# A change to a kernel

A Trainium2 kernel in raw Bass. Each change is traced through the code before it is run; then its result is given, and at the end why.

## The inputs

From the reference program:

~~~python
D_MODEL = 2048
BATCH = 1
SEQ = 256
DEPTH = 1
CHUNK = 64
Q_BLOCK = 128
HEAD_DIM = 64
N_HEADS_DIFF = D_MODEL // (4 * HEAD_DIM)
N_HEADS_SB = D_MODEL // (4 * HEAD_DIM)
N_HEADS_CH = D_MODEL // (4 * HEAD_DIM)
DIFF_WIDTH = N_HEADS_DIFF * 2 * HEAD_DIM
SB_WIDTH = N_HEADS_SB * HEAD_DIM
CH_WIDTH = N_HEADS_CH * HEAD_DIM
MIX_WIDTH = DIFF_WIDTH + SB_WIDTH + CH_WIDTH
QKV_WIDTH = 3 * MIX_WIDTH
LEFT_CHUNKS = 8
BAND = (LEFT_CHUNKS + 1) * CHUNK
MAX_REL = 128
N_REL = (CHUNK - 1) + MAX_REL + 1
D_FF = 5632
CONV_WIDTH = 3
NORM_EPS = 1e-6
SUBLN_EPS = 1e-5
ROPE_THETA = 500000.0
N_MEM = 256
EPS = 1e-6
MLA_HEADS = 8
MLA_NOPE = 128
MLA_ROPE = 64
MLA_V = 128
MLA_Q_LORA = 512
MLA_KV_LORA = 256
DSA_HEADS = 8
DSA_HEAD_DIM = 128
DSA_ROT = DSA_HEAD_DIM // 4
IDX_HEADS = 16
IDX_DIM = 64
IDX_ROT = IDX_DIM // 4
TOPK_MAX = 256
X_HEADS = 4
X_HEAD_DIM = 128
D_FF_2 = 4 * D_MODEL
MIX_WIDTH_2 = MLA_HEADS * MLA_V + DSA_HEADS * DSA_HEAD_DIM
D_IN = int(sum(IN_SPLITS))
def setup_inputs(seed=0):
    out = dict(first_inputs(seed))
    for name, value in second_inputs(seed + 1).items():
        if name != "x":
            out[name + "_2"] = value
    return out
def setup_inputs(seed=0):
    import zlib
    import numpy as np
    out = dict(_drawn_inputs(seed))
    spreads = {}
    factors = {'lambda_q2': 8.0,
     'conv_b': 3.6,
     'g_mix_2': 2.753,
     'g_cq_2': 8.0,
     'g_ckv_2': 8.0,
     'g_cross_2': 8.0,
     'g_mem_2': 8.0,
     'g_mlp_2': 9.619,
     'g_final_2': 7.873}
    for name, (base, spread) in spreads.items():
        noise = np.random.default_rng([zlib.crc32(name.encode()), seed]).standard_normal(out[name].shape)
        drawn = base * np.exp(spread * noise) if base else spread * noise
        out[name] = jnp.asarray(drawn.astype(out[name].dtype))
    for name, factor in factors.items():
        out[name] = (out[name] * factor).astype(out[name].dtype)
    return out
~~~

## The kernel

This version passes the check below. Parts that the changes do not touch are left out, as marked.

~~~python
from contextlib import ExitStack
import numpy as np
import concourse.bass as bass
from concourse import mybir
F32 = mybir.dt.float32
F32R = mybir.dt.float32r
I32 = mybir.dt.int32
ALU = mybir.AluOpType
ACT = mybir.ActivationFunctionType
AX_X = mybir.AxisListType.X
P = 128
TOK = 256
TT = TOK // P
D = 2048
DK = D // P
CHUNK = 64
# ... lines 17 to 19 left out
NH = 8
MIX = 2048
N_REL = 192
IDX_HEADS = 16
TOPK = 64
NEG = -1.0e30
TAKEN = -3.0e38
PHASE = 16
TURNED_COLS = 256
# ... lines 29 to 35 left out
EXPS = "natural_log_exp_and_others"
# ... lines 37 to 77 left out
        self.stage, self.source, self.kind, self.part = stage, source, kind, part
        self.kts, self.k0, self.first, self.width, self.fresh = kts, k0, first, width, fresh
# ... lines 80 to 86 left out
    def add(stage, source, kind, parts, kts, k0=0, width=STRAIGHT_COLS):
# ... lines 88 to 140 left out
ROPED0 = {"k_idx": 0, "k_r": 12, "q_idx": 24, "q_r": 36, "q_d": 48, "k_d": 60}
HEADS_NORMED = {"diff": 3, "sb": 5, "band": 7}
def build_program(nc, dram, out_dram):
# ... lines 144 to 162 left out
        elif g.stage in ADDING:
# ... lines 164 to 171 left out
    with ctx:
        def sbuf(name, shape, dt=F32, scope=ctx):
# ... lines 174 to 182 left out
        consts = sbuf("consts", [P, n_const])
        gains = sbuf("gains", [P, n_gain])
# ... lines 185 to 192 left out
        rel = sbuf("rel", [P, NH, TOK], F32, scope)
# ... lines 194 to 218 left out
        staging = sbuf("staging", [P, TT, 1024], F32, scope)
# ... lines 220 to 249 left out
        mT = sbuf("mT", [P, DK, 2, TOK], F32R, scope)
        memT = sbuf("memT", [P, DK, TOK], F32, scope)
# ... lines 252 to 254 left out
        mem = sbuf("mem", [P, TT, D], F32, scope)
# ... lines 256 to 262 left out
        token_rows = {"attn": row_attn, "ffn": row_ffn, "mem": row_mem, "cross": row_cross, "mlp": row_mlp}
        x_turned = y1[:, :, :].rearrange("p t d -> p (t d)").rearrange("p (k c) -> p k c", k=DK)
# ... lines 265 to 267 left out
        def const(name):
            a, b = const_at[name]
            return consts[:, a:b]
        def gain(name, k):
            a = gain_at[name][0]
            return gains[:, a + k:a + k + 1]
        def unit_source(u):
            g = groups[group_of[u]]
            k = u - g.first + (g.k0 // 2 if g.kind == "straight" else 0)
            return dram[g.source][g.part, k].rearrange("p k c -> p (k c)")
        unit_cols = [unit_source(u).shape[1] for u in range(n_units)]
# ... lines 279 to 289 left out
        def token_stat(col):
            return stats[:, col:col + 1]
# ... lines 292 to 297 left out
        def straight_in(stage):
# ... lines 299 to 301 left out
            both = {"q_rope": cT, "v_mla": cT[:, 4:6], "vx": mT, "out_early": mixedT}.get(stage, xT)
# ... lines 303 to 318 left out
        def copied_out(stage, part, t):
            if stage == "tail":
                return tail[:, t, :]
            dst, first = {"v": (v1, 0), "c_q": (c_q, 8), "q_idx": (staging, 0), "q_rope": (q_rope, 0),
                          "v_mla": (v_m, 0), "q_d": (staging, 2), "k_d": (staging, 4), "v_d": (v_d, 6),
# ... lines 324 to 326 left out
        def copied_scale(stage, t):
            if stage == "v":
                return token_stat(t)
            if stage in ("tail", "c_q", "q_idx", "q_d", "k_d", "v_d"):
                return token_stat(TT + t)
            return token_stat(2 + t) if stage == "vx" else 1.0
        def junk_of(stage, part, t):
            if stage in ("attn", "o_late"):
                return (v1 if stage == "attn" else y1)[:, t, part * 512:(part + 1) * 512]
            if stage == "out_late":
                return (a3_pT if t else a3_p)[:, part]
            if stage == "ox":
                return mem[:, t, part * 512:(part + 1) * 512]
# ... lines 340 to 360 left out
        def head_mask(family, t):
            m0 = token_tile(t)[1]
            return const("blocked")[:, m0:m0 + token_tile(t)[0]] if family == "mla" else index_of[t]
# ... lines 364 to 370 left out
        def tensor_program(e):
            done = [0]
            def input_landed(g, u):
                kt = g.k0 + (u - g.first + 1) * g.per - 1
                if g.stage.startswith("down1"):
                    e.wait_ge(s["act_lo1_done"], kt // 2 + 1)
                elif g.stage.startswith("down2"):
                    e.wait_ge(s["act_lo2_done"], kt // 2 + 1)
                else:
                    if g.stage == "qk":
                        e.wait_ge(s["x_lo"], kt + 1)
                    if g.stage == "kx":
# ... lines 383 to 389 stand in the diff
                        e.wait_ge(s["turned_lo"], 2 * (TURNED0[burst] + kt // 2 + 1))
            def product(u, c):
                g, out = groups[group_of[u]], group_banks(group_of[u])[c]
                cols, slot = unit_cols[u], u % SPLIT_SLOTS
                w_hi, w_lo = hi_w[:, slot, 0:cols], lo_w[:, slot, 0:cols]
# ... lines 395 to 400 stand in the diff
                    e.matmul(out[:, 0:g.width], in_hi[:, at, rows], w_lo[:, cols_k], start=False, stop=False)
                    last = e.matmul(out[:, 0:g.width], in_lo[:, at, rows], w_hi[:, cols_k],
                                    start=False, stop=(kt == g.kts - 1))
# ... lines 404 to 406 left out
            def high_products(u):
# ... lines 408 to 410 left out
                for c in range(2):
                    for k in range(g.per):
                        kt, at = (u - g.first) * g.per + k, k * TURNED_COLS + c * P
                        last = e.matmul(pair[c][:, :], hi_w[:, slot, at:at + P],
                                        both[:, kt].rearrange("p h t -> p (h t)"), start=(kt == 0),
                                        stop=(kt == g.kts - 1), skip_group_check=True)
                    if low_first(u):
                        last.then_inc(s["w_used"], 1)
            def low_products(u):
# ... lines 420 to 422 left out
                for c in range(2):
                    for k in range(g.per):
                        kt, at = (u - g.first) * g.per + k, k * TURNED_COLS + c * P
                        last = e.matmul(pair[c][:, 0:TOK], lo_w[:, slot, at:at + P], both[:, kt, 0, :],
                                        start=False, stop=(kt == g.kts - 1), skip_group_check=True)
# ... lines 428 to 436 left out
            def units(n):
                for u in range(done[0], done[0] + n):
                    g = groups[group_of[u]]
                    if g.kind != "turned":
                        e.wait_ge(s["w_lo"], u + 1)
                    if u == g.first and group_of[u] >= 2:
                        name, count = bank_out[group_of[u] - 2]
                        e.wait_ge(s[name], count)
                    if g.fresh:
                        input_landed(g, u)
                    if g.kind == "turned":
                        turned_products(u)
                        continue
                    for c in range(2):
                        product(u, c)
                done[0] += n
# ... lines 453 to 459 left out
            def turn(burst, src, first, n):
                for pair in range(first, first + n):
# ... lines 462 to 465 left out
                    for k in range(2):
                        for t in range(TT):
                            kt = 2 * pair + k
                            last = e.transpose(bank[:, k * TOK + t * P:k * TOK + (t + 1) * P],
                                               src[:, t, kt * P:(kt + 1) * P], const("ident"))
                    last.then_inc(s["turned_pe"], 1)
            def turn_x(burst, piece):
                if burst == "mix":
                    e.wait_ge(s["x_gained"], 2 * (piece + 1))
                else:
                    e.wait_ge(s["x_added"], add_count[{"ffn": "o_late", "cross": "out_late", "mlp": "ox"}[burst], piece])
                turn(burst, x, 2 * piece, 2)
            def spread_row(name, pairs):
# ... lines 479 to 481 left out
                e.matmul(banks[4][:, 0:TOK], const("ones"), token_rows[name][:, :],
                         start=True, stop=True).then_inc(s["row_spread"], 1)
            def turn_tiles(burst, src, tiles):
                for pair in range((tiles + 1) // 2):
# ... lines 486 to 488 left out
                    for tile in range(2 * pair, min(2 * pair + 2, tiles)):
                        for t in range(TT):
                            j = tile - 2 * pair
                            last = e.transpose(banks[4 + p % 4][:, j * TOK + t * P:j * TOK + (t + 1) * P],
                                               src[:, t, tile * P:(tile + 1) * P], const("ident"))
# ... lines 494 to 506 left out
            def diff_turn(i):
# ... lines 508 to 512 left out
                for k in range(W // P):
                    last = e.transpose(banks[6][:, k * P:(k + 1) * P], p[:, k * P:(k + 1) * P], const("ident"))
# ... lines 515 to 526 left out
            def sb_scores(tile):
                e.wait_ge(s["rowed"], max(row_count["qk", 20 + tile], row_count["qk", 16 + tile]))
                if tile == 0:
                    e.wait_ge(s["diff_maxed"], 4 * NH)
                else:
                    e.wait_ge(s["sb_lin"], 6 * tile - 1)
                for half in range(2):
                    rows, bank = slice(64 * half, 64 * half + 64), banks[4 + half]
# ... lines 535 to 538 left out
            def sb_suffix(h):
# ... lines 540 to 543 left out
                else:
                    e.wait_ge(s["diff_pT"], 2 * NH)
                e.matmul(bank[:, 0:TOK], const("after"), l[:, 0:TOK], start=True, stop=True, skip_group_check=True)
                e.matmul(bank[:, P:TOK], const("ones"), l[:, TOK:SBW], start=False, stop=True, skip_group_check=True)
                e.matmul(bank[:, TOK:SBW], const("after"), l[:, TOK:SBW], start=False, stop=True,
                         skip_group_check=True).then_inc(s["sb_suffixed"], 1)
            def sb_values(h):
# ... lines 551 to 554 left out
                else:
                    e.wait_ge(s["copied"], copy_count["v", 2])
                    e.wait_ge(s["diff_valued"], 4 * NH)
# ... lines 558 to 561 left out
            def band_scores(tile):
# ... lines 563 to 567 left out
                for half in range(2):
                    rows = slice(64 * half, 64 * half + 64)
                    for t in range(TT):
                        e.matmul(banks[4 + half][:, key_cols(t)], qkT[rows, 24 + tile, t * P:(t + 1) * P],
                                 qkT[rows, 28 + tile, 0:token_tile(t)[0]], start=True, stop=True,
                                 skip_group_check=True).then_inc(s["band_scored"], 1)
            def band_turn(i):
# ... lines 575 to 578 left out
                for k in range(W // P):
                    last = e.transpose(banks[6][:, k * P:(k + 1) * P], p[:, k * P:(k + 1) * P], const("ident"))
# ... lines 581 to 601 left out
            def idx_scores(h):
# ... lines 603 to 606 left out
                for t in range(TT):
                    for half in range(2):
                        rows = slice(64 * half, 64 * half + 64)
                        last = e.matmul(banks[4 + (h + half) % 4][:, key_cols(t)],
# ... lines 611 to 614 left out
            def mla_scores(tile):
# ... lines 616 to 620 left out
                for half in range(2):
                    for t in range(TT):
                        tokens, h = slice(t * P, (t + 1) * P), 2 * tile + half
                        e.matmul(banks[4 + half][:, key_cols(t)], q_nT[:, h, tokens], k_nT[:, h, 0:token_tile(t)[0]],
                                 start=(t == 0), stop=False, skip_group_check=True)
                for half in range(2):
                    rows = slice(64 * half, 64 * half + 64)
                    for t in range(TT):
                        tokens = slice(t * P, (t + 1) * P)
                        last = e.matmul(banks[4 + half][:, key_cols(t)], q_rT[rows, tile, tokens],
# ... lines 631 to 652 left out
            def head_turn(family, h):
# ... lines 654 to 659 left out
                tiles = (0, 2, 1, 3) if family == "cross" else (0, 1, 2)
                for at, tile in enumerate(tiles):
                    last = e.transpose(banks[6][:, at * P:(at + 1) * P], p[:, tile * P:(tile + 1) * P], const("ident"))
# ... lines 663 to 717 left out
            for step in range(NH + 3):
                if step >= 3:
                    sb_values(step - 3)
                if 2 <= step < NH + 2:
                    sb_suffix(step - 2)
                units((2, 2, 3, 3, 2, 3, 2, 3, 2, 3, 3)[step])
                if step < NH and step % 2 == 0:
                    sb_scores(step // 2)
            units(1)
            e.wait_ge(s["sb_valued"], 3 * NH)
# ... lines 728 to 736 left out
            turn("y1", y1, 6, 2)
            units(1 + 3)
            for piece in range(3):
# ... lines 740 to 748 stand in the diff
            e.wait_ge(s["row_copied"], 2)
            for piece in range(3):
# ... lines 751 to 764 left out
            e.wait_ge(s["tiled"], TILED0["q_idx"])
# ... lines 766 to 771 left out
            e.wait_ge(s["roped"], ROPED0["q_idx"] + 12)
            turn_tiles("q_idx", staging, 8)
            for h in range(0, IDX_HEADS, 2):
# ... lines 775 to 778 left out
            e.wait_ge(s["roped"], ROPED0["q_r"] + 12)
            e.wait_ge(s["idx_relued"], IDX_HEADS)
            turn_tiles("q_r", q_rope, 4)
            units(8 + 5 + 3)
            e.wait_ge(s["roped"], ROPED0["q_d"] + 12)
            turn_tiles("q_d", staging, 8)
            attend("mla", MLA_FILL)
            units(1)
            e.wait_ge(s["mla_lo"], 8)
            e.wait_ge(s["roped"], ROPED0["k_d"] + 12)
            turn_tiles("k_d", staging, 8)
# ... lines 790 to 792 left out
            e.wait_ge(s["dsa_lo"], 8)
# ... lines 794 to 802 left out
            spread_row("mem", TURNED0["mlp"])
# ... lines 804 to 822 left out
            units(2)
            for piece in range(3):
# ... lines 825 to 833 stand in the diff
        def scalar_program(e):
            done = [0]
# ... lines 836 to 844 left out
            def square_sum(src, col, junk):
# ... lines 846 to 848 left out
                e.activation(junk, src, ACT.Square, accum_out=token_stat(col)).then_inc(s["x_squared"], 1)
# ... lines 850 to 889 left out
            def straight_group(g, n):
                for t in range(TT):
# ... lines 892 to 895 left out
                    if g.stage not in ADDING:
                        out = copied_out(g.stage, g.part, t)
                        e.wait_ge(s["w_used"], 2 * g.last + 1 + t)
                        if g.stage == "q_d":
                            e.wait_ge(s["tiled_pe"], TILED0["q_idx"] + 4)
# ... lines 901 to 906 left out
                        if g.stage == "vx":
                            e.wait_ge(s["root_post"], 4 * (ROOT["mem"] + 1))
                        e.activation(out, group_banks(n)[t][:, 0:g.width], ACT.Copy,
                                     scale=copied_scale(g.stage, t)).then_inc(s["copied"], 1)
                    elif g.stage in ("o_late", "out_late", "ox"):
# ... lines 912 to 921 left out
            def units(n):
                for u in range(done[0], done[0] + n):
                    split_hi(u + SPLIT_SLOTS - 1)
                    if u in out_at:
                        g = groups[out_at[u]]
                        (turned_group if g.kind == "turned" else straight_group)(g, out_at[u])
                done[0] += n
# ... lines 929 to 931 left out
            def turn_hi(burst, gain_name, dst, first, n, dst0=0):
                for pair in range(first, first + n):
                    p = TURNED0[burst] + pair
                    e.wait_ge(s["turned_pe"], p + 1)
                    for k in range(2):
                        kt = 2 * pair + k
                        scale = gain(gain_name, kt) if gain_name else 1.0
                        e.activation(dst[:, dst0 + kt, 0, :], banks[4 + p % 4][:, k * TOK:(k + 1) * TOK], ACT.Copy,
# ... lines 940 to 942 left out
            def rms_squares(name, src, dst, col):
                for t in range(TT):
                    e.activation(dst[:, t, :], src[:, t, :], ACT.Square,
                                 accum_out=token_stat(col + t)).then_inc(s["rms_squared"], 1)
            def turn_tiles(burst, tiles, dst, scale=1.0):
                for pair in range((tiles + 1) // 2):
                    p, w = TILED0[burst] + pair, min(2, tiles - 2 * pair)
# ... lines 950 to 953 left out
            def fine_exp(quarters, rest, out, event):
                e.activation(out, quarters, ACT.Exp, bias=const("eighth"), scale=0.25).then_inc(s[event], 1)
                e.activation(rest, rest, ACT.Exp, bias=const("less_eighth"),
                             scale=0.25).then_inc(s[event], 1)
            def diff_values(i):
# ... lines 959 to 963 left out
                e.activation(banks[7][:, TOK:TOK + P], banks[7][:, 0:P], ACT.Square, scale=scale,
                             accum_out=head_ss(0, t, h)).then_inc(s["diff_valued"], 1)
# ... lines 966 to 975 left out
            def diff_dist(h):
                if h >= 2:
                    e.wait_ge(s["diff_maxed"], 4 * (h - 1))
                e.activation(scaled_dist[:, h % 2, :], const("dist"), ACT.Copy,
                             scale=4 * 2.0 ** -(h + 1)).then_inc(s["diff_dist"], 1)
            def sb_values(h):
# ... lines 982 to 985 left out
                for t in range(TT):
                    e.activation(banks[7][:, TOK + t * HD:TOK + (t + 1) * HD], banks[7][:, t * HD:(t + 1) * HD],
                                 ACT.Square, accum_out=head_ss(1, t, h)).then_inc(s["sb_valued"], 1)
            def sb_ln(h):
                l = a1_s[:, h % 3, 0:SBW]
                if h == 0:
                    e.wait_ge(s["diff_combined"], 10 * NH)
# ... lines 993 to 999 left out
                e.activation(l, l, ACT.Ln, bias=const("one")).then_inc(s["sb_ln"], 1)
# ... lines 1001 to 1004 left out
            def band_valued(i):
# ... lines 1006 to 1009 left out
                e.activation(banks[7][:, TOK:TOK + HD], banks[7][:, 0:HD], ACT.Square, scale=scale,
                             accum_out=head_ss(2, t, h)).then_inc(s["band_valued"], 1)
# ... lines 1012 to 1031 left out
            def head_exp(family, h):
# ... lines 1033 to 1035 left out
                for t in range(TT):
                    keys = head_rows(family, t)
                    e.wait_ge(s[f"{family}_soft"], h + 1 if family == "cross" else 2 * h + t + 1)
                    if family == "cross":
                        e.activation(p[:, keys], banks[4 + h % 2][:, keys], ACT.Exp, bias=small[:, t:t + 1],
                                     accum_out=small[:, 2 + t:3 + t]).then_inc(s["cross_exped"], 1)
                    else:
                        e.activation(p[:, keys], sc[:, keys], ACT.Exp, bias=small[:, t:t + 1], scale=-1.0,
                                     accum_out=small[:, 2 + t:3 + t]).then_inc(s[f"{family}_exped"], 1)
# ... lines 1045 to 1066 left out
            def turned_hi(dst, src, gain_name, piece):
                for kt in range(4 * piece, 4 * piece + 4):
                    e.activation(dst[:, kt, 0, :], src[:, kt, :], ACT.Copy,
                                 scale=gain(gain_name, kt)).then_inc(s["x_hi" if gain_name == "attn" else "mem_hi"], 1)
            def x_hi(piece):
                e.wait_ge(s[f"xT_landed{piece}"], 16)
                turned_hi(xT, x_turned, "attn", piece)
            def x_squares(t):
# ... lines 1075 to 1082 stand in the diff
            split_hi(0)
            x_hi(1)
            split_hi(1)
# ... lines 1086 to 1088 left out
            units(2)
            x_squares(0)
            units(2)
# ... lines 1092 to 1103 stand in the diff
                if 3 <= step < 19:
                    diff_turn(step - 3)
                if 2 <= step < 18:
# ... lines 1107 to 1112 left out
            e.preload_act_table_set(EXPS)
            for step in range(NH + 3):
                if step >= 3:
                    sb_values(step - 3)
                if 1 <= step < NH + 1:
                    sb_ln(step - 1)
                if 2 <= step < NH + 2:
# ... lines 1120 to 1129 left out
            e.preload_act_table_set(EXPS)
# ... lines 1131 to 1134 left out
            units(3)
            e.wait_ge(s["w_used"], 2 * (last_unit["o_early"] + 1))
            for piece in range(3):
# ... lines 1138 to 1147 stand in the diff
            units(6)
            e.wait_ge(s["w_used"], 2 * (last_unit["down1_1"] + 1))
            for piece in range(3):
# ... lines 1151 to 1162 left out
            rms_squares("ckv", c_kv, low_kv, 4)
# ... lines 1164 to 1170 left out
            rms_squares("cq", c_q, low_q, 6)
            root("cq", stats[:, 6:6 + TT], TT)
            units(3)
            turn_hi("cq", "cq", cT, 0, 2)
# ... lines 1175 to 1182 stand in the diff
                e.activation(idx_buffer(h), banks[4 + h % 4][:, 0:3 * P], ACT.Relu,
                             scale=64 ** -0.5).then_inc(s["idx_relued"], 1)
            units(1 + 3)
# ... lines 1186 to 1188 left out
            e.preload_act_table_set(EXPS)
# ... lines 1190 to 1196 left out
            e.preload_act_table_set(ROOTS)
            e.wait_ge(s["w_used"], 2 * (last_unit["out_early"] + 1))
            e.wait_ge(s["memT_landed"], 16)
            for piece in range(4):
                turned_hi(mT, memT, "mem", piece)
                units(1)
# ... lines 1203 to 1211 stand in the diff
            units(2)
            turn_x("cross", 3)
            root("cross", stats[:, 0:TT], TT)
            units(2 + 8 + 3)
            e.preload_act_table_set(EXPS)
# ... lines 1217 to 1231 left out
            e.preload_act_table_set(ROOTS)
            units(2)
            for piece in range(3):
# ... lines 1235 to 1244 stand in the diff
            units(n_units - done[0])
            for t in range(TT):
                square_of(groups[-1], t)
                e.wait_ge(s["x_squared"], squares[0])
                e.wait_ge(s["root_pre"], ROOT_PRE[ROOT[f"final{t}"]])
                e.activation(token_stat(64), token_stat(SUMS + 4 * t + 3), ACT.Sqrt, bias=token_stat(141),
# ... lines 1251 to 1254 left out
                e.activation(x[:, t, cols], x[:, t, cols], ACT.Copy,
                             scale=token_stat(t)).then_inc(s["final_scaled"], 1)
            e.wait_ge(s["final_scaled"], TT)
            e.dma_start(out_dram[P:TOK, 1024:], x[:, 1, 1024:]).then_inc(s["stored"], 16)
        def vector_program(e):
# ... lines 1260 to 1322 left out
            def add_straight(g, n, t):
# ... lines 1324 to 1328 left out
                if g.stage == "out_early":
# ... lines 1330 to 1340 left out
            def units(n):
                for u in range(done[0], done[0] + n):
                    split_lo(u + SPLIT_SLOTS - 1)
                    if u in out_at:
                        g = groups[out_at[u]]
                        (turned_group if g.kind == "turned" else straight_group)(g, out_at[u])
                done[0] += n
# ... lines 1348 to 1350 left out
            def mean_plus_eps(view, n, eps):
                root_step(e.tensor_scalar(view, view, 1.0 / n, eps, ALU.mult, ALU.add))
# ... lines 1353 to 1359 left out
                e.scalar_tensor_tensor(t, r, -0.5, v, ALU.mult, ALU.mult).then_inc(s["root_post"], 1)
                e.wait_ge(s["root_post"], 4 * n + 2)
                e.tensor_tensor(t, t, r, ALU.mult).then_inc(s["root_post"], 1)
                e.wait_ge(s["root_post"], 4 * n + 3)
                e.scalar_tensor_tensor(v, t, 1.5, r, ALU.add, ALU.mult).then_inc(s["root_post"], 1)
# ... lines 1365 to 1382 left out
            def final_rest(t):
                col, rest, rest_mean, less_half = SUMS + 4 * t, token_stat(140), token_stat(141), token_stat(142)
# ... lines 1385 to 1392 left out
            def final_scales(t):
                col, r, step, less_half, n = SUMS + 4 * t, token_stat(64), token_stat(128), token_stat(142), FINAL_POST + 4 * t
                e.wait_ge(s["x_squared"], SQUARED0["final0"] + 7 + t)
                e.wait_ge(s["root_pre"], roots[0])
                e.tensor_scalar(step, token_stat(col + 3), -0.5 / D, less_half, ALU.mult,
# ... lines 1398 to 1401 left out
                e.scalar_tensor_tensor(step, step, r, r, ALU.mult, ALU.mult).then_inc(s["root_post"], 1)
                e.wait_ge(s["root_post"], n + 3)
                e.scalar_tensor_tensor(token_stat(t), step, 1.5, r, ALU.add, ALU.mult).then_inc(s["root_post"], 1)
                e.wait_ge(s["root_post"], n + 4)
            def diagonal_row(name, col):
                scale = stats[:, col:col + TT].unsqueeze(2).to_broadcast([P, TT, P])
                e.tensor_tensor(token_rows[name][:, :].rearrange("p (t k) -> p t k", t=TT),
                                const("ident").unsqueeze(1).to_broadcast([P, TT, P]), scale,
# ... lines 1410 to 1413 left out
            def turn_lo(burst, gain_name, dst, first, n, dst0=0):
                for pair in range(first, first + n):
                    p = TURNED0[burst] + pair
                    e.wait_ge(s["turned_hi"], 2 * (p + 1))
                    for k in range(2):
                        kt = 2 * pair + k
                        scale = gain(gain_name, kt) if gain_name else 1.0
                        e.scalar_tensor_tensor(dst[:, dst0 + kt, 1, :], banks[4 + p % 4][:, k * TOK:(k + 1) * TOK],
# ... lines 1422 to 1425 left out
            def turned_lo(dst, src, gain_name, piece):
                hi, lo = ("x_hi", "x_lo") if gain_name == "attn" else ("mem_hi", "mem_lo")
                for kt in range(4 * piece, 4 * piece + 4):
                    e.wait_ge(s[hi], kt + 1)
                    e.scalar_tensor_tensor(dst[:, kt, 1, :], src[:, kt, :], gain(gain_name, kt),
                                           dst[:, kt, 0, :].bitcast(F32), ALU.mult, ALU.subtract).then_inc(s[lo], 1)
            def x_lo(piece):
                turned_lo(xT, x_turned, "attn", piece)
            def rms_scales(name, n, col):
                e.wait_ge(s["rms_squared"], RMS0[name] + TT)
                mean_plus_eps(stats[:, col:col + TT], n, 1e-6)
                root(name, stats[:, col:col + TT], TT)
            def rms_scaled(name, src, dst, n, col):
                rms_scales(name, n, col)
                for t in range(TT):
                    e.tensor_scalar(dst[:, t, :], src[:, t, :], token_stat(col + t), None,
                                    ALU.mult).then_inc(s["rms_normed"], 1)
            def head_norm(name, branch, c0, w, eps):
# ... lines 1444 to 1449 left out
                for t in range(TT):
                    view = y1[:, t, c0:c0 + 8 * w].rearrange("p (h c) -> p h c", c=w)
                    scale = ss1[:, 16 * branch + 8 * t:16 * branch + 8 * t + 8].unsqueeze(2).to_broadcast([P, 8, w])
                    e.tensor_tensor(view, view, scale, ALU.mult).then_inc(s["head_normed"], 1)
# ... lines 1454 to 1493 left out
            def sb_softplus(h):
# ... lines 1495 to 1500 left out
                else:
                    e.wait_ge(s["diff_turned"], 2 * NH)
# ... lines 1503 to 1505 left out
                e.tensor_tensor(diagonal, diagonal, const("causal").unsqueeze(1).to_broadcast([P, 2, P]),
# ... lines 1507 to 1516 left out
            def sb_weights(h):
# ... lines 1518 to 1522 left out
                e.tensor_tensor(diagonal, diagonal, const("causal").unsqueeze(1).to_broadcast([P, 2, P]),
                                ALU.mult).then_inc(s["sb_w"], 1)
            def band_soft(i):
# ... lines 1526 to 1533 left out
                if i == 0:
                    e.wait_ge(s["rel_masked"], NH)
                    e.wait_ge(s["sb_valued"], 3 * NH)
# ... lines 1537 to 1539 left out
                e.tensor_tensor_reduce(sc, scores, rel[:, h, m0:m0 + W], 1.0, TAKEN, ALU.add, ALU.max,
# ... lines 1541 to 1594 left out
            def attend(family, fill):
                for step in range(11):
# ... lines 1597 to 1601 left out
                        head_scale(family, step)
                    if family == "mla" and step == 6:
# ... lines 1604 to 1613 stand in the diff
                    if n:
                        e.wait_ge(s["roped"], n)
                    else:
                        e.wait_ge(s["trig_sin"], 2)
                    e.tensor_tensor(t1, x1, co, ALU.mult).then_inc(s["roped"], 1)
                    e.tensor_tensor(t2, x2, si, ALU.mult).then_inc(s["roped"], 1)
                    e.tensor_tensor(t3, x1, si, ALU.mult).then_inc(s["roped"], 1)
                    e.wait_ge(s["roped"], n + 2)
                    e.tensor_tensor(x2, x2, co, ALU.mult).then_inc(s["roped"], 1)
                    e.wait_ge(s["roped"], n + 3)
# ... lines 1624 to 1630 stand in the diff
                if name == "k_r":
                    e.wait_ge(s["tiled_pe"], 1)
                for j in range(2):
# ... lines 1634 to 1638 left out
            def trigonometry():
                e.wait_ge(s["pos_landed"], 16)
                step_of(trig, "trig_step", e.tensor_copy(posf[:, :], pos[:, :]))
                for t in range(TT):
                    step_of(trig, "trig_step", e.tensor_scalar(angle[:, t, :], const("freq"), posf[:, t:t + 1], None,
# ... lines 1644 to 1678 left out
            x_lo(2)
            split_lo(2)
            x_lo(3)
# ... lines 1682 to 1687 stand in the diff
            for g in groups[0:2]:
# ... lines 1689 to 1700 stand in the diff
                    lams[:, 2 * j, :], lams[:, 2 * j, :], lams[:, 2 * j + 1, :], 1.0, 0.0, ALU.mult, ALU.add,
                    stats[:, 8 + j:9 + j]))
# ... lines 1703 to 1713 stand in the diff
                if 2 <= step < 18:
                    diff_combine(step - 2)
                units(2)
            e.wait_ge(s["diff_valued"], 4 * NH)
            head_norm("diff", 0, 0, 2 * HD, 1e-5)
            units(1)
            for step in range(NH + 3):
                if 2 <= step < NH + 2:
                    sb_log(step - 2)
                if 1 <= step < NH + 1:
                    sb_softplus(step - 1)
                if 2 <= step < NH + 2:
                    sb_weights(step - 2)
                units((2, 2, 3, 3, 2, 3, 2, 3, 2, 3, 3)[step])
            e.wait_ge(s["sb_valued"], 3 * NH)
# ... lines 1729 to 1735 left out
            e.wait_ge(s["band_valued"], 4 * NH)
            head_norm("band", 2, 1536, HD, 1e-6)
            units(2)
            turn_lo("y1", "y1", xT, 6, 2)
            units(3)
            for piece in range(3):
# ... lines 1742 to 1750 stand in the diff
            spread_row("ffn")
            units(last_unit["down1_1"] + 1 - done[0])
            units(6)
# ... lines 1754 to 1767 left out
            e.tensor_scalar(w_i, w_i, IDX_HEADS ** -0.5, None, ALU.mult).then_inc(s["w_idx_scaled"], 1)
# ... lines 1769 to 1774 left out
            units(3)
            for t in range(TT):
# ... lines 1777 to 1788 stand in the diff
                    if h == 0:
                        e.tensor_scalar(index_of[t], part, w, None, ALU.mult).then_inc(s["idx_added"], 1)
# ... lines 1791 to 1796 left out
            e.wait_ge(s["idx_added"], 2 * IDX_HEADS)
            rope("q_r", q_rope[:, :, :].rearrange("p t (h d) -> p t h d", d=64), 8, 32)
            units(3)
            for t in range(TT):
                W, m0 = token_tile(t)
                select_step(e.tensor_tensor(index_of[t], index_of[t], const("mask")[:, m0:m0 + W], ALU.add))
# ... lines 1803 to 1810 left out
            rope("q_d", staging[:, :, :].rearrange("p t (h d) -> p t h d", d=P), 8, 16)
# ... lines 1812 to 1816 left out
            for piece in range(4):
                turned_lo(mT, memT, "mem", piece)
# ... lines 1819 to 1824 left out
            rms_scales("mem", D, 2)
            diagonal_row("mem", 2)
# ... lines 1827 to 1831 left out
            spread_row("mem")
# ... lines 1833 to 1841 left out
            units(2)
            for piece in range(3):
# ... lines 1844 to 1852 stand in the diff
            spread_row("mlp")
            units(n_units - done[0])
            for t in range(TT):
# ... lines 1856 to 1858 left out
                for piece in range(2 if t else 3):
                    cols = slice(512 * piece, 512 * piece + 512)
                    e.tensor_scalar(x[:, t, cols], x[:, t, cols], token_stat(t), None,
                                    ALU.mult).then_inc(s["final_scaled_dve"], 1)
        def sync_program(e):
# ... lines 1864 to 1869 left out
            for piece in range(4):
                tiles = slice(4 * piece, 4 * piece + 4)
                e.dma_start(x_turned[:, tiles, :], dram["xT"][:, tiles, :]).then_inc(s[f"xT_landed{piece}"], 16)
                weights(piece, piece + 1)
            weights(4, 5)
            e.dma_start(x[:, 0, :], dram["x"][0:P, :]).then_inc(s["x_landed0"], 16)
            weights(5, 7)
            e.dma_start(x[:, 1, :], dram["x"][P:TOK, :]).then_inc(s["x_landed1"], 16)
            weights(7, 8)
            e.dma_start(gains[:, DK:], dram["gains"][:, DK:]).then_inc(s["gains_landed"], 16)
            e.dma_start(consts[:, P:], dram["consts"][:, P:]).then_inc(s["consts_landed"], 16)
# ... lines 1881 to 1890 left out
        def gpsimd_program(e):
            e.wait_ge(s["consts_landed"], 16)
            e.dma_start(lams[:, :, :], bass.AP(tensor=dram["lambdas"].tensor, offset=0,
                                               ap=[[0, P], [HD, 4], [1, HD]])).then_inc(s["lams_landed"], 16)
            e.dma_start(rel[:, :, :], dram["rel"]).then_inc(s["rel_landed"], 16)
            e.wait_ge(s["act_lo1_done"], PAIRS1)
            e.dma_start(steps1[:, :], bass.AP(tensor=dram["final_gain_1"].tensor, offset=0,
                                              ap=[[0, P], [1, D]])).then_inc(s["end_gain1_landed"], 16)
            e.wait_ge(s["x_squared"], SQUARED0["cross"])
            e.dma_start(pos[:, :], dram["positions"]).then_inc(s["pos_landed"], 16)
            e.wait_ge(s["dsa_scored"], 8)
            e.dma_start(memT[:, :, :], dram["memT"]).then_inc(s["memT_landed"], 16)
            e.dma_start(mem[:, :, :], dram["mem"].rearrange("(t p) d -> p t d",
                                                            p=P)).then_inc(s["mem_landed"], 16)
            e.wait_ge(s["act_lo2_done"], PAIRS2)
            e.dma_start(steps2[:, :], bass.AP(tensor=dram["final_gain"].tensor, offset=0,
# ... lines 1907 to 1913 left out
def lay_turned(w):
    k, c = w.shape
    per = min(4, k // P)
    return np.ascontiguousarray(w.reshape(k // P // per, per, P, c // TURNED_COLS, TURNED_COLS).transpose(3, 0, 2, 1, 4))
def lay_straight(w, width=STRAIGHT_COLS):
    k, c = w.shape
    return np.ascontiguousarray(w.reshape(k // P // 2, 2, P, c // width, width).transpose(3, 0, 2, 1, 4))
def lay_tokens(x):
    return np.ascontiguousarray(x.T.reshape(DK, P, TOK).transpose(1, 0, 2))
# ... lines 1923 to 1927 left out
def constants():
# ... lines 1929 to 1931 left out
    mask = np.where(k // CHUNK <= q // CHUNK, 0.0, NEG)
    parts = {
# ... lines 1934 to 1937 left out
        "mask": mask, "blocked": -mask,
        "dist": np.where(mask == 0.0, -np.abs(q - k), NEG),
# ... lines 1940 to 1943 left out
def kernel(**inputs):
# ... lines 1945 to 1950 left out
    gains = {
        "attn": i["attn_norm"][0], "ffn": i["ffn_norm"][0],
        "y1": np.concatenate([np.tile(i["diff_subln"][0], NH), i["sb_norm"][0].ravel(), i["ch_norm"][0].ravel()]),
        "conv0": i["conv_w"][0, 0], "conv1": i["conv_w"][0, 1], "conv2": i["conv_w"][0, 2], "convb": i["conv_b"][0],
        "mix": i["g_mix_2"][0], "cq": i["g_cq_2"][0], "ckv": i["g_ckv_2"][0], "cross": i["g_cross_2"][0],
        "mem": i["g_mem_2"][0], "mlp": i["g_mlp_2"][0],
    }
    arrays = {
        "x": i["x"][0], "mem": i["mem_2"][0], "xT": lay_tokens(i["x"][0]), "memT": lay_tokens(i["mem_2"][0]),
        "consts": constants(),
        "gains": np.concatenate([lay_gain(gains[n]) for n, _ in GAINS], axis=1),
        "lambdas": np.concatenate([i["lambda_q1"], i["lambda_k1"], i["lambda_q2"], i["lambda_k2"]]),
        "rel": lay_relative(i["rel_bias"][0]),
# ... lines 1964 to 1983 left out
    dram = {n[3:]: nc.dram_tensor(n, a.shape, mybir.dt.from_np(a.dtype), kind="ExternalInput").ap()
            for n, a in arrays.items()}
    out = nc.dram_tensor("out", (TOK, D), F32, kind="ExternalOutput").ap()
    build_program(nc, dram, out)
    r = run_bass_kernel_spmd(nc, [arrays], core_ids=[0])
    return r.results[0]["out"].reshape(1, TOK, D)
~~~

## The check

Each version is built for the chip and then run in the instruction-level simulator with its race detector on. The run must end, and the outputs must be finite and agree with the reference within bounds. A version can fail by a data race, a semaphore race, a deadlock, NaN or inf, wrong values, a read of memory that it has not written, or a refusal by the build. The simulator fills memory that was never written with NaN and refuses most reads of bytes that still belong to an earlier tile.

## Change 1, to the kernel above

~~~diff
--- before.py
+++ after.py
@@ -383,7 +383,7 @@
                         e.wait_ge(s["mem_lo"], kt + 1)
                     burst = {"o_early": "y1", "o_late": "y1", "gate": "ffn", "tail": "mix",
                              "q_nope": "cq", "k_nope": "ckv", "qx": "cross", "up2": "mlp"}.get(g.stage)
-                    heads = {"out_early": ("mla_lo", 0), "out_late": ("dsa_lo", 8), "ox": ("cross_lo", 0)}.get(g.stage)
+                    heads = {"out_early": ("mla_lo", 0), "out_late": ("dsa_lo", 8)}.get(g.stage)
                     if heads:
                         e.wait_ge(s[heads[0]], kt + 1 - heads[1])
                     if burst:
@@ -395,6 +395,8 @@
                 in_hi, in_lo = straight_in(g.stage)
                 for k in range(g.per):
                     kt = (u - g.first) * g.per + k
+                    if g.stage == "ox" and g.fresh and c == 0:
+                        e.wait_ge(s["cross_lo"], kt + 1)
                     at = kt if g.stage.startswith("down") else 12 + kt if g.stage == "ox" else g.k0 + kt
                     rows, cols_k = slice(c * P, (c + 1) * P), slice(k * g.width, (k + 1) * g.width)
                     e.matmul(out[:, 0:g.width], in_hi[:, at, rows], w_hi[:, cols_k], start=(kt == 0), stop=False)
@@ -740,9 +742,9 @@
                 units(1)
                 turn_x("ffn", piece)
                 units(1)
-            units(1)
+            units(2)
             turn_x("ffn", 3)
-            units(4)
+            units(3)
             spread_row("ffn", TURNED0["mix"])
             units(last_unit["down1_1"] + 1 - done[0])
             units(6)
@@ -825,9 +827,9 @@
                 units(1)
                 turn_x("mlp", piece)
                 units(1)
-            units(1)
+            units(2)
             turn_x("mlp", 3)
-            units(4)
+            units(3)
             spread_row("mlp", TURNED0["mlp"] + 8)
             units(n_units - 4 - done[0])
             last_units(4)
@@ -1075,8 +1077,8 @@
                 e.wait_ge(s[f"x_landed{t}"], 16)
                 for piece in range(4):
                     square_sum(x[:, t, 512 * piece:512 * piece + 512], SUMS + 4 * t + piece, junk_of("attn", piece, t))
+            e.dma_start(gains[:, 0:DK], dram["gains"][:, 0:DK]).then_inc(s["first_gains_landed"], 16)
             e.dma_start(consts[:, 0:P], dram["consts"][:, 0:P]).then_inc(s["ident_landed"], 16)
-            e.dma_start(gains[:, 0:DK], dram["gains"][:, 0:DK]).then_inc(s["first_gains_landed"], 16)
             e.preload_act_table_set(ROOTS)
             e.wait_ge(s["first_gains_landed"], 16)
             x_hi(0)
@@ -1092,12 +1094,12 @@
             x_squares(1)
             units(1)
             root("attn", stats[:, 0:TT], TT)
-            units(7)
+            units(6)
             e.wait_ge(s["gains_landed"], 16)
             e.wait_ge(s["lam_step"], 4)
+            e.preload_act_table_set(EXPS)
             fine_exp(lam_n.bitcast(I32), lam_x, lam_n, "lam_exped")
-            e.preload_act_table_set(EXPS)
-            units(13)
+            units(1 + 13)
             for step in range(20):
                 if step >= 4:
                     diff_values(step - 4)
@@ -1138,10 +1140,9 @@
                 units(1)
                 turn_x("ffn", piece)
                 units(1)
-            units(1)
+            units(2)
             e.wait_ge(s["w_used"], 2 * (last_unit["o_late"] + 1))
             turn_x("ffn", 3)
-            units(1)
             root("ffn", stats[:, 0:TT], TT)
             units(last_unit["down1_1"] + 1 - done[0])
             e.preload_act_table_set(ROOTS)
@@ -1175,8 +1176,8 @@
             units(11 + 3)
             turn_tiles("q_idx", 8, q_idxT)
             for h in range(IDX_HEADS):
-                if h % 4 == 0:
-                    units(2)
+                if h % 2 == 0:
+                    units(2 if h == 0 else 1 if h < IDX_HEADS - 2 else 0)
                 e.wait_ge(s["idx_scored"], h + 1)
                 if h >= 4:
                     e.wait_ge(s["idx_added"], 2 * (h - 3))
@@ -1203,9 +1204,12 @@
             turn_x("cross", 0)
             units(2)
             turn_x("cross", 1)
+            units(1)
             e.wait_ge(s["mem_landed"], 16)
-            rms_squares("mem", mem, mem, 2)
-            units(4 + 1)
+            for t in range(TT):
+                e.activation(mem[:, t, :], mem[:, t, :], ACT.Square,
+                             accum_out=token_stat(2 + t)).then_inc(s["rms_squared"], 1)
+                units(2)
             e.wait_ge(s["w_used"], 2 * (last_unit["out_late"] + 1))
             turn_x("cross", 2)
             root("mem", stats[:, 2:2 + TT], TT)
@@ -1235,10 +1239,9 @@
                 units(1)
                 turn_x("mlp", piece)
                 units(1)
-            units(1)
+            units(2)
             e.wait_ge(s["w_used"], 2 * (last_unit["ox"] + 1))
             turn_x("mlp", 3)
-            units(1)
             root("mlp", stats[:, 0:TT], TT)
             units(last_unit["down2_2"] + 1 - done[0])
             e.preload_act_table_set(ROOTS)
@@ -1604,10 +1607,11 @@
                         e.wait_ge(s["copied"], copy_count["k_d", 5])
                         rope("k_d", staging[:, :, :].rearrange("p t (h d) -> p t h d", d=P), 8, 16)
                     units(fill[step])
-            def rope(name, view, n_heads, half):
-                step, shape, n = 32 // half, [P, n_heads, half], ROPED0[name]
+            def rope(name, view, n_heads, half, tiles=range(TT)):
+                step, shape = 32 // half, [P, n_heads, half]
                 t1, t2, t3 = (r[:, 0:n_heads * half].rearrange("p (h f) -> p h f", h=n_heads) for r in rope_tmp)
-                for t in range(TT):
+                for t in tiles:
+                    n = ROPED0[name] + 6 * t
                     x1, x2 = view[:, t, :, 0:half], view[:, t, :, half:2 * half]
                     co = cos[:, t, 0:32:step].unsqueeze(1).to_broadcast(shape)
                     si = sin[:, t, 0:32:step].unsqueeze(1).to_broadcast(shape)
@@ -1624,7 +1628,6 @@
                     e.tensor_tensor(x1, t1, t2, ALU.subtract).then_inc(s["roped"], 1)
                     e.wait_ge(s["roped"], n + 4)
                     e.tensor_tensor(x2, x2, t3, ALU.add).then_inc(s["roped"], 1)
-                    n += 6
             def rotated_key(name, src, half):
                 rope(name, src.unsqueeze(2), 1, half)
                 e.wait_ge(s["roped"], ROPED0[name] + 12)
@@ -1682,6 +1685,7 @@
             e.wait_ge(s["warmed"], 1)
             units(5)
             token_scales("attn", 8)
+            e.wait_ge(s["ident_landed"], 16)
             diagonal_row("attn", 0)
             units(3)
             spread_row("attn")
@@ -1689,12 +1693,6 @@
                 for c in range(2):
                     times_row("qk", 2 * g.part + c)
             units(2)
-            e.wait_ge(s["rel_landed"], 16)
-            for h in range(NH):
-                if h >= 4:
-                    units(1 - h % 2)
-                e.scalar_tensor_tensor(rel[:, h, :], rel[:, h, :], 4.0, const("mask"),
-                                       ALU.mult, ALU.add).then_inc(s["rel_masked"], 1)
             e.wait_ge(s["lams_landed"], 16)
             for j in range(2):
                 step_of(lam, "lam_step", e.tensor_tensor_reduce(
@@ -1703,11 +1701,18 @@
             step_of(lam, "lam_step", e.tensor_scalar(lam_n.bitcast(I32), lam_x, 4.0, -0.5, ALU.mult, ALU.add))
             step_of(lam, "lam_step", e.scalar_tensor_tensor(lam_x, lam_x, 4.0, lam_n.bitcast(I32),
                                                             ALU.mult, ALU.subtract))
+            units(2)
             e.wait_ge(s["lam_exped"], 2)
             step_of(lam, "lam_step", e.tensor_tensor(lam_x, lam_x, lam_n, ALU.mult))
             step_of(lam, "lam_step", e.tensor_tensor(stats[:, 10:11], stats[:, 9:10], stats[:, 8:9], ALU.subtract))
             step_of(lam, "lam_step", e.tensor_scalar(neg_lam, stats[:, 10:11], -0.2, None, ALU.add))
-            units(13)
+            units(1)
+            e.wait_ge(s["rel_landed"], 16)
+            for h in range(NH):
+                e.scalar_tensor_tensor(rel[:, h, :], rel[:, h, :], 4.0, const("mask"),
+                                       ALU.mult, ALU.add).then_inc(s["rel_masked"], 1)
+                units(1)
+            units(4)
             for step in range(20):
                 if 1 <= step < 17:
                     diff_soft(step - 1)
@@ -1742,9 +1747,8 @@
                 units(1)
                 turn_x("ffn", piece)
                 units(1)
-            units(1)
+            units(2)
             turn_x("ffn", 3)
-            units(1)
             token_scales("ffn", 8)
             diagonal_row("ffn", 0)
             units(3)
@@ -1777,12 +1781,14 @@
                 e.tensor_scalar(x[:, t, :], x[:, t, :], token_stat(t), None, ALU.mult).then_inc(s["x_scaled"], 1)
                 units(4)
             e.wait_ge(s["copied"], copy_count["q_idx", 1])
-            rope("q_idx", staging[:, :, :].rearrange("p t (h d) -> p t h d", d=64), IDX_HEADS, 8)
-            units(3)
+            for t in range(TT):
+                rope("q_idx", staging[:, :, :].rearrange("p t (h d) -> p t h d", d=64), IDX_HEADS, 8, [t])
+                units(1)
+            units(1)
             e.wait_ge(s["w_idx_scaled"], 1)
             for h in range(IDX_HEADS):
-                if h % 4 == 0:
-                    units(2)
+                if h % 2 == 0:
+                    units(2 if h == 0 else 1 if h < IDX_HEADS - 2 else 0)
                 e.wait_ge(s["idx_relued"], h + 1)
                 for t in range(TT):
                     w, part = tail[:, t, 384 + h:385 + h], idx_buffer(h)[:, key_cols(t)]
@@ -1844,9 +1850,8 @@
                 units(1)
                 turn_x("mlp", piece)
                 units(1)
-            units(1)
+            units(2)
             turn_x("mlp", 3)
-            units(1)
             token_scales("mlp", 8)
             diagonal_row("mlp", 0)
             units(3)
~~~

### Trace

1. The hunks in order.
- Tensor `input_landed`: the "ox" entry leaves `heads`; semaphore `cross_lo`.
- Tensor `product`: a `cross_lo` wait per `kt`, for "ox", fresh, `c == 0`.
- Tensor, ffn and mlp: `units(1)/turn_x 3/units(4)` becomes 2/turn/3; banks 4..7.
- Scalar start: the DMAs of gains[:,0:DK] and consts[:,0:P] swap.
- Scalar lam: units 7+13 become 6+14, and the EXPS preload goes before `fine_exp`.
- Scalar and vector, ffn and mlp: one unit moves ahead of `turn_x 3`.
- Scalar and vector, index heads: units every second head.
- Scalar mem: the two squares are spread among units.
- Vector `rope`: a `tiles` argument; q_idx is roped one token tile at a time.
- Vector: a wait on `ident_landed` before `diagonal_row("attn", 0)`.
- Vector: rel masking moves behind the lambda steps.

2. ox wait. The old wait for a fresh unit was `kt + 1` with its last kt. Now `e.wait_ge(s["cross_lo"], kt + 1)` stands before the three matmuls of each kt of c=0. With per=2: unit 0 waits 1, then 2; unit 1 waits 3, then 4. Token block c=1 follows on the same engine and reads the same kt values, already waited for. Does dropping `g.k0` matter? `at = 12 + kt` indexes from the group-relative kt, and `unit_source` takes weights from `g.k0 // 2` in ox's own tensor; four cross heads fit kt 0..3 with k0=0. The largest wait is 4, no stricter than before. The `burst` lookup gives None for ox. The wait falls inside an open accumulation group, which delays the group but changes no data.

3. ffn turn. Unit totals after the loop: tensor 2+3=5 (was 1+4); vector 2+3=5 (was 1+1+3); scalar 2, then the rest by `done[0]`. Can the extra gate unit before `turn_x("ffn", 3)` need piece 3? A gate unit covers 4 kt, since `lay_turned` uses `min(4, k // P)`. o_late reads kt 12..15, so two units per part and eight in all. The loop runs six units. At most three gate units precede the turn if the loop ends on gate unit 0: unit 0, then units 1 and 2. Gate unit 2 has last kt 11 and needs `2 * (TURNED0 + 5 + 1)`, the second half of piece 2, which the loop has turned on all three engines. Only unit 3 needs piece 3, and it comes after the turn.

4. Could scalar or vector block in that second unit? `split_hi(u + SPLIT_SLOTS - 1)` reuses the slot of u-1, so it needs gate unit 1 finished at most, which needs piece 1. No gate group output is due before its fourth unit. Scalar keeps `w_used >= 2 * (last_unit["o_late"] + 1)` before overwriting tiles 12..15 of xT, so the products still reading y1 there are finished. Scalar `root` and vector `token_scales` follow the same number of units as before, so the squares made inside those units still precede them.

5. mlp turn. Same pattern; ox has 4 kt and two units per part, and `units(2)` precedes the loop. up2 units 0 and 1 run before piece 3 is turned and need pieces 0 and 1 only. The wait on ox's last use stays in front of `turn_x("mlp", 3)`.

6. DMA swap. Each DMA has its own semaphore, and scalar still waits `first_gains_landed` 16 before `x_hi(0)`. Who reads the identity early? `diagonal_row` on vector reads `const("ident")`, now behind `ident_landed >= 16`, the full count of a single DMA. The Trainium skill's page "DMA: Bandwidth & Descriptors" says two DMAs on one queue complete in no guaranteed order, so this explicit wait is the right kind. The tensor engine's own early waits are left out.

7. Lambda counts. Vector, from the start: 5+3+2=10 units, then four lam steps, units(2), `lam_exped >= 2`, three steps, units(1), eight of units(1), units(4). That is 10+2+1+8+4=25; the old order gave 5+3+2+(1+1)+13=25. Scalar: 2+2+1+6=11, then 14 gives 25.
Is there a cycle? Scalar waits `lam_step >= 4` with 11 units done; vector reaches step 4 after 10 units, which need scalar splits of its first 10 only. Vector's units 10 and 11 precede its wait for `lam_exped`; unit 11 needs scalar's twelfth unit, which comes after `fine_exp`, itself needing only step 4. The chain is step 4, exp, scalar unit 11, vector unit 11, no loop.

8. Constants for `fine_exp` and rel. `const("eighth")` lies in the second consts DMA. gpsimd waits `consts_landed` before issuing the lams DMA and the rel DMA; vector waits `lams_landed` before step 1, and scalar waits for step 4, so the chain holds without the rel wait in front. Rel masking itself keeps `rel_landed >= 16`. Its printed reader `band_soft(0)` waits `rel_masked >= NH`, on the same engine and long after. The EXPS preload now precedes the Exp calls and follows the `root("attn")` Sqrt; units in between use Copy.

9. Index heads. Old count 2 at h=0,4,8,12 = 8. New: 2 at h=0, 1 at h=2,4,6,8,10,12, 0 at h=14, total 8 on both engines. The tensor loop body is left out. Taking one unit per pair as the totals suggest: before h=2j the engines run relative unit j+1, which can need tensor unit j+1, issued after score pair j at the latest. Pair j reuses banks last used by pair j-2, heads up to 2j-3, already relued. For j=1 no reuse; for j=6 heads up to 9 are needed and 12 are done. Scalar's `idx_added >= 2 * (h - 3)` at h=2j-1 asks for heads up to 2j-4, while vector has added through 2j-1. No cycle is visible.

10. Rope. `n = ROPED0[name] + 6 * t` gives q_idx 24 and 30, equal to the old running n. Six increments per tile and waits n, n+2, n+3, n+4 are unchanged. q_idx: t=0, one unit, t=1, two units: 3 as before. Does the unit between the tiles need the tensor engine beyond its `roped` wait? It needs that unit itself used. Both q_idx parts were already copied, and scalar runs `units(11 + 3)` before taking these turns, which puts tensor past that unit; the tensor lines that would confirm it are left out. Later writes of q_d into staging wait `tiled_pe`.

11. mem squares. Scalar: 1+2+2=5 units, as 4+1. Each Square has the old operands, accumulates into `token_stat(2 + t)` and increments `rms_squared` once. Tile 1 is squared three units later, still before `root("mem")`. Vector's `rms_scales("mem", D, 2)` waits for both; its exact place is left out, but it must meet scalar's root, which comes after the cross turn 2. In-place rows of mem have no printed second reader before junk use.

12. Weighing. All unit totals agree, every moved read keeps a wait, and no new buffer appears. The riskiest new access is the ox product reading heads as they land, closed by `e.wait_ge(s["cross_lo"], kt + 1)`; second is the tile-wise q_idx rope against hidden tensor order, a possible deadlock only. The forecast is that the version will pass.

Verdict before the run: it passes the check (chance of passing: 84 in 100).

### Result

The version passed the check. It also gave the right result on a Trainium2 chip.

## Why change 1 passed

A near version failed with a data race:

~~~text
RaceCondition: Single-core race (core 0)
READ(consts) without proper synchronization with prior op WRITE(consts) that updates ident_landed to 16, but this READ only waited on ident_landed >= 0. The prior op is SDMA packets on HWDGE queue of Activation (qActDynamicHW) engines 0,1,2,3,4,5,6,7,8,9,10,11,12,13,14,15 (#1 on engine 0).
Prior Instruction I-1694 : ACT DMACopy out=[dt.float32@consts_set:[[1315, 128], [1, 128]]] in=[dt.float32@in_consts_set:[[1315, 128], [1, 128]]] queue=qActDynamicHW mode=Copy oob_is_err=True cce_op=AluOpType.bypass single_packet=False ant_dge_precooked=True  update:S[ident_landed]+=16
[cut]
~~~

From that version to this one:

~~~diff
--- before.py
+++ after.py
@@ -1686,4 +1686,5 @@
             units(5)
             token_scales("attn", 8)
+            e.wait_ge(s["ident_landed"], 16)
             diagonal_row("attn", 0)
             units(3)
~~~

The weak place is the swap on the Activation queue. `gains[:, 0:DK]` is now issued before `consts[:, 0:P]`, while vector's `diagonal_row("attn", 0)` reads `const("ident")`. What keeps it right is `e.wait_ge(s["ident_landed"], 16)` before that call.

The near version differs only by lacking this line. Its message names a READ of `consts` that waited on `ident_landed >= 0`, against I-1694, the `DMACopy` of `[1, 128]` columns that adds 16 to `ident_landed`. The reader is not printed; `diagonal_row` is the likely one.

In the earlier kernel the identity copy was issued first. Both copies span 128 partitions, so each likely runs on all 16 engines. The Trainium skill's DMA page says the semaphore increment is a strongly ordered write, landing after every earlier write of that SDMA engine. The full 16 on `first_gains_landed` thus likely covered the identity too, for vector reads that follow a gain-dependent step. After the swap the identity comes second, and a gains count says nothing about it. The rule is from the skill page; that the checker credited this order is inferred.

The trace in hindsight. The forecast was right. Step 6 decided it: it found the identity read behind `ident_landed >= 16`, though not the order through `first_gains_landed` that the swap took away. Step 12 is false in "The riskiest new access is the ox product": the near version's run puts the race at the identity read. Step 9 is false in "asks for heads up to 2j-4": `2 * (h - 3)` at h=2j-1 is 4j-8, two per head, so heads 0 to 2j-5; the wait is weaker and the conclusion stands. Steps 3, 5, 9, 10 and 11 rested partly on left-out lines or a guess about them; the pass settles their deadlock doubts in the simulator, and the chip run gave the right result.

To carry over. When two DMAs on one queue swap places, list the readers of the one now issued later that had waited only on the other's semaphore, and check that each now waits for its own full count, or for the full count of a DMA issued after it on the same queue and engines, itself or through an engine that has waited for it.
